# A change to a kernel

A Trainium2 kernel in raw Bass. Each change is traced through the code before it is run; then its result is given, and at the end why.

## The inputs

From the reference program:

~~~python
D_MODEL = 2048
BATCH = 1
SEQ = 256
DEPTH = 1
CTX_LEN = 256
GRID_W = 64
MIX_W = 2 * D_MODEL
SSD_W = MIX_W // 2
SSD_HEADS = 32
SSD_HEAD_DIM = SSD_W // SSD_HEADS
SSD_GROUPS = 8
SSD_STATE = 128
SSD_CHUNK = 128
CONV_W = 5
MLP_W = MIX_W - SSD_W
MLP_GROUPS = 16
MLP_GROUP_DIM = MLP_W // MLP_GROUPS
MLP_CHUNK = 128
GN = SSD_GROUPS * SSD_STATE
XBC_W = SSD_W + 2 * GN
DT_W = 2 * SSD_HEADS
IN_W = XBC_W + DT_W + SSD_W + 3 * MLP_W
EPS = 1e-6
DEPTH_2 = 2
N_EVEN = (DEPTH_2 + 1) // 2
N_ODD = DEPTH_2 // 2
A_HEAD_DIM = 64
A_HEADS = D_MODEL // 128
A_KV_HEADS = A_HEADS // 8
A_WIDTH = A_HEADS * A_HEAD_DIM
A_KV_WIDTH = A_KV_HEADS * A_HEAD_DIM
WINDOW = 128
A_BLOCK = 128
ROPE_THETA = 10000.0
B_HEAD_DIM = 128
B_HEADS = (D_MODEL // 2) // B_HEAD_DIM
B_WIDTH = B_HEADS * B_HEAD_DIM
B_CHUNK = 16
LB_FLOOR = 1e-30
C_HEAD_DIM = 128
C_HEADS = D_MODEL // C_HEAD_DIM
C_WIDTH = C_HEADS * C_HEAD_DIM
C_BLOCK = 128
EVEN_IN = sum(EVEN_SPLITS)
EVEN_MIX = A_WIDTH + B_WIDTH
def setup_inputs(seed=0):
    out = dict(first_inputs(seed))
    for name, value in second_inputs(seed + 1).items():
        if name != "x":
            out[name + "_2"] = value
    return out
def setup_inputs(seed=0):
    import zlib
    import numpy as np
    out = dict(_drawn_inputs(seed))
    spreads = {}
    factors = {'ctx': 4.622,
     'c_ctx': 4.426,
     'b_ada': 4.169,
     'g_post': 3.173,
     'conv_b': 8.0,
     'd_skip': 5.058,
     'g_ssd': 4.526,
     'g_v': 8.0,
     'b_s': 5.33,
     'g_mlp': 4.696,
     'ln_even_2': 4.652,
     'q_norm_a_2': 8.0,
     'k_norm_a_2': 8.0,
     'sinks_a_2': 7.825,
     'g_norm_b_2': 7.903,
     'ln_odd_2': 5.619}
    for name, (base, spread) in spreads.items():
        noise = np.random.default_rng([zlib.crc32(name.encode()), seed]).standard_normal(out[name].shape)
        drawn = base * np.exp(spread * noise) if base else spread * noise
        out[name] = __import__('jax').numpy.asarray(drawn.astype(out[name].dtype))
    for name, factor in factors.items():
        out[name] = (out[name] * factor).astype(out[name].dtype)
    return out
~~~

## The kernel

This version passes the check below. Parts that the changes do not touch are left out, as marked.

~~~python
import numpy as np
import concourse.bass as bass
from concourse import mybir
from contextlib import ExitStack
F32 = mybir.dt.float32
F32R = mybir.dt.float32r
ALU = mybir.AluOpType
ACT = mybir.ActivationFunctionType
AX = mybir.AxisListType
P = 128
D = 2048
KT = D // P
# ... lines 13 to 15 left out
NCOL = 512
UPC = 8
# ... lines 18 to 25 left out
IN_W = XBC_W + DT_W + 4 * SSD_W
# ... lines 27 to 75 left out
    return base, np.stack(lev, 1).astype(f).reshape(P, 8 * P)
PHASES = [
    ("B0", 1, "wide", 512), ("BD", 1, "pair", 320), ("B1", 1, "half", 256), ("X", 4, "wide", 512), ("C", 2, "feat", 512),
    ("V", 4, "tok", 512), ("U", 4, "tok", 512), ("M", 4, "tok", 512), ("S", 4, "tok", 512),
    ("O1", 8, "tok2", 512),
    ("BF0", 1, "feat", 512), ("BQ0", 1, "pile", 512), ("BF1", 1, "pile", 512), ("BQ1", 1, "pile", 512),
    ("AK", 1, "tok", 256), ("AQ", 2, "tok", 512), ("BI", 2, "tok", 512), ("BG", 2, "tok", 512), ("AG", 2, "tok", 512),
    ("O2", 4, "tok", 512),
    ("CQ0", 1, "feat", 512), ("CK0", 1, "pile", 512), ("CV0", 1, "tok", 512),
    ("CR", 9, "quad", 512), ("CG", 4, "tok", 512), ("O3", 4, "tok", 512),
]
AW4 = 4
PREFIX = [("ada", 0, v) for v in range(AW4)]
PREFIX += [("cols", 0, 0), ("ada", 1, 0), ("half", 0, 0), ("ada", 1, 1), ("ada", 1, 2), ("w", 0, 0), ("ada", 1, 3), ("cols", 1, 0), ("w", 0, 1)]
for _e in range(2, UPC - 1):
    PREFIX += [("ada", _e, v) for v in range(AW4)] + [("w", 0, 2 * _e - 2), ("cols", _e, 0), ("w", 0, 2 * _e - 1)]
PREFIX += [("ada", UPC - 1, v) for v in range(AW4)] + [("w", 0, m) for m in range(12, 16)]
LOADS = [x for x in PREFIX if x[0] == "ada"]
for _m in range(16):
    _at = len([x for x in PREFIX[:PREFIX.index(("w", 0, _m))] if x[0] in ("ada", "w")])
    LOADS.insert(max(AW4, _at - (4 if _m < 14 else 0)), ("w", 0, _m))
EARLY, RING = 3, 7
def ada_slot(n):
    return n if n < EARLY else EARLY + (n - EARLY) % RING
def ada_uses(n):
    return len([m for m in range(n + 1) if ada_slot(m) == ada_slot(n)])
def tellers(ph, mode, j):
    banks = banks_of(ph, mode, j)
    return banks[0:4:2] if mode == "pile" or mode == "quad" and j % 3 < 2 else banks[:-1]
X1_ORDER = [(0, 0), (0, 1), (1, 0), (1, 1), (0, 2), (1, 2), (0, 3), (1, 3)]
X1_DONE = [1 + max(n for n, (_, p) in enumerate(X1_ORDER) if p == q) for q in range(4)]
GATE_BEAT = [-13, -11, -9, -7, -3] + [19 + (19 * n) // 13 for n in range(27)]
O1_ORDER = [(0, 1), (1, 1), (0, 0), (1, 0), (2, 1), (3, 1), (2, 0), (3, 0)]
O1_LAST = {r: n for n, (r, g) in enumerate(O1_ORDER) if not g}
GSUM_BEAT = [GATE_BEAT[8 * q + 7] for q in range(4)]
PAIR0 = {"BQ0": 1, "BF1": 1, "BQ1": 1, "AK": 1, "CK0": 1, "CV0": 1, "CG": 1, "O3": 1}
def pair_of(ph, j):
    if ph == "CR":
        return j // 3 % 2
    return (j + PAIR0.get(ph, 0)) % 2
def banks_of(ph, mode, j):
    if mode == "wide":
        return [0, 1, 2, 3]
    if mode == "half":
        return [0, 1]
    if mode == "pair":
        return []
    if mode == "tok2":
        r, g = O1_ORDER[j]
        return [] if g else [2 * (r % 2), 2 * (r % 2) + 1]
    if mode == "pile" or mode == "quad" and j % 3 < 2:
        x = 2 * pair_of(ph, j)
        return [x, x + 1, 2 - x, 3 - x]
    return [2 * pair_of(ph, j), 2 * pair_of(ph, j) + 1]
LEV0, LEV1 = 20, 38
HEAD_BEAT = 66
HGRN_BEAT = 68
TURN_BEAT = (96, 97, 98, 99, 101, 103, 105, 106)
_users = sorted([(HEAD_BEAT + 4 * (h // 2), "scores", h) for h in range(A_H)] + [(HGRN_BEAT + 4 * g, "hgrn", g) for g in range(4)]
# ... lines 135 to 141 stand in the diff
    s = 2 ** (l - 1)
    return a.rearrange("p (n s) -> p n s", s=2 * s)[:, :, s:2 * s]
def later(a, l):
    return a.rearrange("p (n s) -> p n s", s=2 ** (l - 1))
def level(a, l, up):
    s = 2 ** (l - 1)
    return a.rearrange("p h (n s) -> p (h n) s", s=2 * s)[:, :, up * s:(up + 1) * s]
def two_blocks_kernel(nc, ins, out):
    chunk0, c = {}, 0
    before, told = {}, {}
    uses, tells = [0] * 4, [0] * 4
    for name, n, mode, _ in PHASES:
        chunk0[name] = c
        for j in range(n):
            before[name, j], told[name, j] = list(uses), list(tells)
            for b in banks_of(name, mode, j):
                uses[b] += 1
            for b in tellers(name, mode, j):
                tells[b] += 1
        c += n
    mode_of = {name: mode for name, _, mode, _ in PHASES}
    ncol_of = {name: ncol for name, _, _, ncol in PHASES}
    names = [name for name, *_ in PHASES]
    count_of = {name: n for name, n, _, _ in PHASES}
    def next_ncol(name, j):
        if j + 1 < count_of[name]:
            return ncol_of[name]
        k = names.index(name) + 1
        return ncol_of[names[k]] if k < len(names) else None
    base = nc.sbuf_base
    base = (base + 31) // 32 * 32
    def at(name, kb, shape, dt=F32):
        t = nc.alloc_sbuf_tensor_at(name, shape, dt, offset=base + int(kb * 1024))
        return t
    RAW = at("raw", 0, [P, 4, 2, NCOL])
    RAW7 = at("raw_first", 128, [P, RING, 4, 2, 256])
    RAW3 = at("raw_early", 48, [P, EARLY, 4, 2, 256])
    ada_raw = lambda n: RAW3[:, n] if n < EARLY else RAW7[:, ada_slot(n) - EARLY]
    WHI = at("w_hi", 16, [P, 4, 2, NCOL], F32R)
    WLO = at("w_lo", 32, [P, 4, 2, NCOL], F32R)
    pile = lambda w: w.rearrange("p k n -> p (k n)").rearrange("p (k n) -> p k n", k=4)
    HBOTH = at("h_both", 48, [P, 2, 2, KT, SEQ], F32R)
    HHI, HLO = HBOTH[:, 0], HBOTH[:, 1]
    kb = 192
    CON = at("con", kb, [P, NCONST]); kb += NCONST * 4 / 1024
    VT = at("vec_t", kb, [P, 4, P]); kb += 2
    BCS = at("bc_small", kb, [P, 160]); kb += 0.625
    kb += 0.5
    MOD = at("mod", kb, [P, 6, KT]); kb += 0.375
    ADAV = at("ada_v", kb, [P, 48, 2]); kb += 0.375
    STAT = at("stat", kb, [P, 64]); kb += 0.25
    DTV = at("dt", kb, [P, 4, 64]); kb += 1
    ACS = at("acs", kb, [P, 3, NT, 64]); kb += 1.5
    WCX = at("w_ctx", kb, [P, NT, 64]); kb += 0.5
    ART = at("acs_rows", kb, [64, SEQ]); kb += 1
    assert kb * 1024 + base <= nc.sbuf_usable_end, kb
    con = lambda n, r=P: CON[0:r, CAT[n]:CAT[n] + dict(CONST)[n]]
    vec = lambda n, k, w=1: VT[:, VEC[n][0], VEC[n][1] + k:VEC[n][1] + k + w]
    XT = at("x_T", 80, [P, 2, KT, SEQ])
# ... lines 201 to 206 left out
    SC = at("c_wide", 190, [P, KT, 32])
# ... lines 208 to 222 left out
    V = at("v", 64, [P, NT, D])
    T = at("t", 96, [P, NT, D])
# ... lines 225 to 235 left out
    GHI = at("g_hi", 112, [P, KT, SEQ], F32R)
    GLO = at("g_lo", 128, [P, KT, SEQ], F32R)
# ... lines 238 to 296 left out
    with ctx:
# ... lines 298 to 321 left out
        t_ok, gate_ok, gate_free, tsq_ok, tstd_ok, tn_ok, h_turned, h_hi, h_lo = (sem(n) for n in (
            "t_ok", "gate_ok", "gate_free", "tsq_ok", "tstd_ok", "tn_ok", "h_turned", "h_hi", "h_lo"))
        yg_ok, ysq_ok, ystd_ok, yn_ok = (sem(n) for n in (
            "yg_ok", "ysq_ok", "ystd_ok", "yn_ok"))
        gg_done, gg_ok, osq_ok, o_ok, ostd_ok, x_ok = (sem(n) for n in (
            "gg_done", "gg_ok", "osq_ok", "o_ok", "ostd_ok", "x_ok"))
# ... lines 328 to 345 left out
        def full(eng, ph, j, b, i=0, step=1):
            if b == banks_of(ph, mode_of[ph], j)[-1]:
                last = 2 * UPC - 1 if ph == "B0" else (chunk0[ph] + j + 1) * UPC
                eng.wait_ge(unit_used, last if isinstance(i, int) and i == 0 else i * (step * UPC) + last)
            elif b not in tellers(ph, mode_of[ph], j):
                eng.wait_ge(unit_used, (chunk0[ph] + j) * UPC + UPC // 2)
# ... lines 352 to 378 left out
        def split_steps(eng, one, ph, c, j, mid, evict, last=False, before_evict=3, start=3):
            n, nn = ncol_of[ph], next_ncol(ph, j)
            for u in range(3, UPC):
# ... lines 382 to 385 left out
            for u in range(before_evict):
                if not last:
                    one(c + 1, u, nn)
                if UPC + u in mid:
                    mid[UPC + u]()
            evict()
        @block.sync
        def _(sp):
# ... lines 394 to 407 left out
            def load(ph, c, j, src, col, n, kt0=0, side=None):
                if not isinstance(c, int):
                    col = sp.snap(col)
                for u in range(UPC):
                    sp.wait_ge(lo_ready, c * UPC + u - 3)
                    k = (kt0 + 2 * u) % (w_of[src].shape[1])
# ... lines 414 to 417 left out
            def load_pile(c, src, col):
                for u in range(UPC):
                    sp.wait_ge(lo_ready, c * UPC + u - 3)
# ... lines 421 to 454 left out
            cO = chunk0["O1"]
            for j, (r, g) in enumerate(O1_ORDER):
# ... lines 457 to 459 left out
                load("O1", cO + j, 0, "w_out", r * NCOL, NCOL, kt0=KT * g, side=lambda u: gate_load(8 * j + u))
# ... lines 461 to 473 left out
            for j in range(4):
                load("O2", j + chunk0["O2"], 0, "w_out_even_2", j * NCOL, NCOL, kt0=8)
# ... lines 476 to 493 left out
        def _(pe):
            def passes(l, r):
                return ((l[0], r[0]), (l[0], r[1]), (l[1], r[0]))
            def unit(ph, c, u, pair, first, last, kt0=0, mode=None, turn=0, m=None, free={}, ts=range(NT), kks=range(2), mid={}):
                mode, n = mode_of[ph] if mode is None else mode, ncol_of.get(ph, NCOL)
                if kks[-1]:
                    pe.wait_ge(lo_ready, (c * UPC + u if m is None else m) + 1)
                s = (u if m is None else m) % 4
                done = []
                if mode in ("wide", "half", "pair"):
                    bank = SB[1:3] if mode == "pair" else ACC
                    for b in range(4 if mode == "wide" else 2):
                        if b in free:
                            pe.wait_ge(acc_free[b], free[b])
                        for kk in kks:
# ... lines 509 to 511 left out
                            for x, (l, r) in enumerate(passes(w, h)):
                                o = nc.tensor.matmul(bank[b][:].rearrange("p (a t) -> p a t", a=2), l, r,
                                                     start=first and kk == 0 and x == 0, stop=last and kk == 1 and x == 2)
# ... lines 515 to 517 left out
                    if mode == "pair":
                        if m == 1:
                            pe.wait_ge(mod_ok, 2)
                        for kk in range(2):
                            kt = 2 * u + kk
                            w = WHI[:, s, kk, 256:384]
                            nc.tensor.matmul(SB[0][:].rearrange("p (a t) -> p a t", a=2), w, HHI[:, :, kt, :],
                                             start=first and kk == 0, stop=last and kk == 1, skip_group_check=True)
                            o = nc.tensor.matmul(SB[0][0:64, :].rearrange("p (a t) -> p a t", a=2), w[:, 0:64], HLO[:, :, kt, :],
                                                 start=False, stop=last and kk == 1, skip_group_check=True)
                        done = [(0, o)]
                elif mode == "feat":
                    for b4 in range(4):
                        b = 2 * pair + b4 // 2
                        for kk in range(2):
# ... lines 533 to 535 left out
                            for m, (l, r) in enumerate(passes(w, h)):
                                o = nc.tensor.matmul(ACC[b][:, (b4 % 2) * SEQ:(b4 % 2 + 1) * SEQ], l, r,
                                                     start=first and kk == 0 and m == 0 and b4 % 2 == 0,
                                                     stop=last and kk == 1 and m == 2, skip_group_check=True)
                        if b4 % 2:
                            done.append((b, o))
                elif mode == "pile":
                    for i in range(2):
                        b = 2 * ((pair + u // 4) % 2) + i
# ... lines 545 to 555 left out
                else:
                    for t in ts:
                        b = 2 * pair + t
                        for kk in range(2):
                            kt = (2 * u + kk + turn) % KT
                            h = tuple(H[:, kt, t * P:(t + 1) * P] for H in left(kt0))
                            w = (WHI[:, s, kk, 0:n], WLO[:, s, kk, 0:n])
                            for m, (l, r) in enumerate(passes(h, w)):
                                o = nc.tensor.matmul(ACC[b][:, 0:n], l, r, start=first and kk == 0 and m == 0,
                                                     stop=last and kk == 1 and m == 2)
                        done.append((b, o))
                if last and mode != "pile":
# ... lines 568 to 570 left out
            def left(kt0):
                return {0: (HHI[:, 0], HLO[:, 0]), KT: (GHI, GLO), 1: (HHI[:, 1], HLO[:, 1])}[kt0]
            def chunk(ph, c, j, i=0, hooks={}, kt0=0, first=True, last=True, pair=None, mode=None, turn=0, ahead={}, split=False):
                mode = mode_of[ph] if mode is None else mode
                pair = pair_of(ph, j) if pair is None else pair
                for u in range(4 if split else UPC):
                    free = {}
                    if mode == "pile" and u % 4 == 0:
                        free = {b: before[ph, j][b] for b in banks_of(ph, mode_of[ph], j)[u // 2:u // 2 + 2]}
                    elif u == 0 and first:
                        for b in banks_of(ph, mode_of[ph], j + 2 if mode == "tok2" else j):
                            n = before[ph, j][b]
                            if n or not isinstance(i, int):
                                if mode in ("wide", "half"):
                                    free[b] = i + n
                                else:
                                    pe.wait_ge(acc_free[b], i + n)
                    lastu = last and u == UPC - 1
                    if u in ahead:
                        ahead[u]()
                    done = unit(ph, c, u, pair, first and u == 0, lastu, kt0, mode, turn, free=free)
                    done[-1][1].then_inc(unit_used, 1)
                    if u in hooks:
                        hooks[u]()
                if split:
                    for t in range(NT):
                        for u in range(4, UPC):
                            done = unit(ph, c, u, pair, False, u == UPC - 1, kt0, mode, turn, ts=(t,))
                            if t:
                                done[-1][1].then_inc(unit_used, 1)
                            if t == 0 and u in hooks:
                                hooks[u]()
# ... lines 603 to 627 left out
            for kind, r, u in PREFIX:
# ... lines 629 to 637 left out
                else:
                    pe.wait_ge(h_ok, u // 2 * 2 + 2)
                    kks = (1,) if u == 0 else range(2)
                    mid = {0: lambda: ada_turn(UPC - 1)} if u == 12 else {}
# ... lines 642 to 700 left out
            hk = {1: turn_dt, 5: lambda: turn_ctx_b(0, 0), 7: lambda: turn_ctx_b(0, 1)}
            chunk("B1", chunk0["B1"], 0, hooks=hk)
            X0, C0 = chunk0["X"], chunk0["C"]
            hk = {4 + cb: (lambda cb=cb: turn_ctx_b(1, cb)) for cb in range(4)}
            hk[1] = lambda: turn_ctx_b(0, 2)
            hk[3] = lambda: (pe.wait_ge(dtr_ok, 1), turn_ctx_b(0, 3))
            hk[4] = lambda: turn_ctx_b(1, 0)
            hk[7] = lambda: (turn_ctx_b(1, 3), pe.wait_ge(t_free, 8), cums())
            chunk("X", X0, 0, hooks=hk)
            chunk("X", X0 + 1, 1, hooks={
                4 + cb: (lambda cb=cb: (pe.wait_ge(cums_ok, 6), turn_x(8 + cb, cb))) for cb in range(4)})
            with pe.Fori(0, 2) as i:
                hk = {4 + cb: (lambda cb=cb: ((pe.wait_ge(st_free, i * 2 + 1 + cb) if cb < 2 else None),
                                              turn_x(i * 4 + 12 + cb, cb))) for cb in range(4)}
                hk[2] = lambda: states(i)
                chunk("X", i + (X0 + 2), 2, i=i, hooks=hk)
            hk = {4 + cb: (lambda cb=cb: ((pe.wait_ge(st_free, 5 + cb) if cb < 2 else None), turn_x(20 + cb, cb)))
                  for cb in range(3)}
            hk[2] = lambda: states(2)
            chunk("C", C0, 0, hooks=hk)
            chunk("C", C0 + 1, 1, hooks={0: lambda: turn_x(23, 3), 4: lambda: states(3)})
# ... lines 722 to 748 left out
                    o.then_inc(yo_done, 1)
            def ssd_y(g, r):
                pe.wait_ge(m_ok, g * 4 + r + 1)
                if g and r == 0:
                    pe.wait_ge(y_ok, g)
                for t in range(NT):
                    for k in range(NT):
                        for c in (0, 64):
                            o = nc.tensor.matmul(SB[2][c:c + 64, t * 256 + r * HD:t * 256 + (r + 1) * HD],
                                                 MM[:, r % 2, k, t * P + c:t * P + c + 64],
                                                 XH[:, k, bass.ds(g * 256 + r * HD, HD)], start=k == 0, stop=k == NT - 1,
                                                 tile_position=(0, c))
                o.then_inc(y_done, 1)
            def ssd_hooks(g):
                return {0: lambda: ssd_cb(g), 3: lambda: ssd_y(g, 0), 4: lambda: ssd_y(g, 1),
                        5: lambda: ssd_y(g, 2), 6: lambda: ssd_y(g, 3)}
            cV, cU, cM, cS, cO = (chunk0[n] for n in ("V", "U", "M", "S", "O1"))
            chunk("V", cV, 0)
            chunk("V", cV + 1, 1)
            chunk("V", cV + 2, 2)
            chunk("V", cV + 3, 3)
            chunk("U", cU, 0, hooks={7: lambda: [mix(x) for x in range(4)]})
            chunk("U", cU + 1, 1, hooks={1: lambda: [mix(x) for x in range(4, 8)]})
            chunk("U", cU + 2, 2, hooks=ssd_hooks(0))
            chunk("U", cU + 3, 3, hooks=ssd_hooks(1))
            for i in range(2):
                chunk("M", i * 2 + cM, 0, i=i, hooks=ssd_hooks(i * 2 + 2))
                chunk("M", i * 2 + (cM + 1), 1, i=i, hooks=ssd_hooks(i * 2 + 3))
            chunk("S", cS, 0, hooks=ssd_hooks(6))
            chunk("S", cS + 1, 1, hooks=ssd_hooks(7))
            def gate_rows(q):
                pe.wait_ge(gate_used, q * 8 + 8)
                if q == 0:
                    pe.wait_ge(h_lo, 32)
                nc.tensor.matmul(SB[q][:], con("one"), GAC[:, q % 2, :], start=True, stop=True).then_inc(gg_done, 1)
            def turn_half(src, ok, n_ok, x, k0, prior):
                b = x % 4
                pe.wait_ge(ok, n_ok)
                if x >= 4:
                    pe.wait_ge(h_lo, 16 * k0 + 2 * (x - 3))
                else:
                    pe.wait_ge(prior[0], prior[1])
                for k in range(2):
                    for t in range(NT):
                        kt = 2 * x + k
                        o = nc.tensor.transpose(SB[b][:, k * SEQ + t * P:k * SEQ + (t + 1) * P], src[:, t, kt * P:(kt + 1) * P], con("ident"))
                o.then_inc(h_turned, 1)
            def gate_beats(j):
                def beat(b):
                    for q in range(4):
                        if b == GSUM_BEAT[q]:
                            gate_rows(q)
                return {u: (lambda u=u: beat(8 * j + u)) for u in range(UPC)}
            chunk("S", cS + 2, 2, hooks={7: lambda: turn_half(T, tn_ok, 2, 0, 0, (y_ok, 8))})
            hk = {u: (lambda u=u: turn_half(T, tn_ok, 2, u + 1, 0, (y_ok, 8))) for u in range(7)}
            chunk("S", cS + 3, 3, hooks=hk)
            pe.wait_ge(h_lo, 16)
            for j, (r, g) in enumerate(O1_ORDER):
# ... lines 807 to 815 stand in the diff
                def ahead(u):
                    for x in turns.get(u, ()):
                        turn_head(L, x)
                    pe.wait_ge(h_lo, 16 * (L + 2) + 2 * u + 2)
                chunk(ph, c, 0, ahead={u: (lambda u=u: ahead(u)) for u in range(UPC)})
            def rstd_rows(L):
                pe.wait_ge(rstd_ok, L + 1)
                pe.wait_ge(h_lo, 16 * (L + 3))
                for t in range(NT):
                    o = nc.tensor.matmul(SB[3][:, t * P:(t + 1) * P], ST3[:, 12 + t:13 + t].to_broadcast([P, P]), con("ident"),
                                         start=True, stop=True)
                o.then_inc(rb_done, 1)
            def att_level(hb, l):
                n = hb * 9 + l
                if l == 0:
                    pe.wait_ge(ki_ok, hb + 1)
                    pe.wait_ge(bq_ok, hb + 1)
                    pe.wait_ge(h_lo, 48)
                else:
                    pe.wait_ge(wl_ok, 8 * hb + l)
                if n >= 2:
                    hb_, l_ = divmod(n - 2, 9)
                    pe.wait_ge(*((aw_ok, hb_ + 1) if l_ == 8 else (at_ok, 8 * hb_ + l_ + 1)))
                for h in range(4):
                    if l == 8:
                        o = nc.tensor.matmul(SB[2 * (n % 2)][:, h * P:(h + 1) * P], KI[:, hb, h, 0:P],
                                             QD[:, hb, h, P:], start=True, stop=True)
                        continue
                    for k in range(NT):
                        sl = slice(k * P, (k + 1) * P)
                        if l == 0:
                            o0 = (h % 2) * 256 + k * P
                            o = nc.tensor.matmul(SB[2 * (n % 2) + h // 2][:, o0:o0 + P], KI[:, hb, h, sl], BQ_[:, hb, h, sl],
                                                 start=True, stop=True)
                        else:
                            o0 = (2 * h + k) * 64
                            for c in (0, 64):
                                o = nc.tensor.matmul(later(SB[2 * (n % 2)][c:c + 64, o0:o0 + 64], l),
                                                     KI[:, hb, h, k * P + c:k * P + c + 64],
                                                     right(QD[:, hb, h, sl], l), start=True, stop=True,
                                                     tile_position=(0, c))
                o.then_inc(at_done, 1)
            def turn_q(n):
                pe.wait_ge(rope_ok, (1, 1, 2, 3, 3)[n])
                pe.wait_ge(at_ok, 16)
                pe.wait_ge(aw_ok, 2)
                if n >= 4:
                    pe.wait_ge(qt_ok, n - 3)
                for y in range(2):
                    for t in range(NT):
                        pair = 2 * (n - (n > 2)) + y
                        src = KD[:, t, y].rearrange("p c e -> p (c e)") if n == 2 else AQ[:, t, pair * P:(pair + 1) * P]
                        o = nc.tensor.transpose(SB[n % 4][:, y * SEQ + t * P:y * SEQ + (t + 1) * P], src, con("ident"))
                o.then_inc(aq_turned, 1)
            def side_bank(n):
                pe.wait_ge(qt_ok, 5)
                if n >= 2:
                    pe.wait_ge(side_free, n - 1)
# ... lines 874 to 949 left out
            C2 = chunk0["BF0"]
            beats2 = lambda c: {u: (lambda u=u: side2(8 * c + u)) for u in range(UPC)}
            head_chunk(0, "BF0", C2, {0: (0, 1), 1: (2, 3), 2: (4, 5), 3: (6, 7)})
            cc = 1
            for ph in ("BQ0", "BF1", "BQ1", "AK", "AQ", "BI", "BG", "AG"):
                for j in range(count_of[ph]):
                    chunk(ph, C2 + cc, j, hooks=beats2(cc))
                    cc += 1
            chunk("O2", C2 + cc, 0, kt0=1, turn=8, hooks=beats2(cc),
                  ahead={u: (lambda u=u: pe.wait_ge(y2_lo, 2 * u + 2)) for u in range(UPC)})
            for j in range(1, 4):
                chunk("O2", C2 + cc + j, j, kt0=1, turn=8,
                      hooks={u + 1: (lambda u=u: turn_head(1, u)) for u in range(6)} if j == 3 else {})
            def stick_scores(h):
                pe.wait_ge(qk_ok, 4 * (h // 4) + 4)
                pe.wait_ge(h_lo, 64)
# ... lines 966 to 1000 left out
            def side3(b):
# ... lines 1002 to 1008 left out
                for x in range(8):
                    if b == TURN3_BEAT[x]:
                        turn_y3(x)
            C3 = chunk0["CQ0"]
            beats3 = lambda cc: {u: (lambda u=u: side3(8 * cc + u)) for u in range(UPC)}
            head_chunk(1, "CQ0", C3, {3: (6, 7)})
            chunk("CK0", C3 + 1, 0, hooks={1: lambda: rstd_rows(1)})
            chunk("CV0", C3 + 2, 0)
            for j in range(9):
                chunk("CR", C3 + 3 + j, j, mode="tok" if j % 3 == 2 else "pile", hooks=beats3(3 + j))
            for j in range(4):
                chunk("CG", C3 + 12 + j, j, hooks=beats3(12 + j))
            chunk("O3", C3 + 16, 0, kt0=KT, hooks=beats3(16),
                  ahead={u: (lambda u=u: pe.wait_ge(y2_lo, 16 + u + 1)) for u in range(UPC)})
            for j in range(1, 4):
                chunk("O3", C3 + 16 + j, j, kt0=KT, split=j == 3)
        @block.scalar
        def _(act):
            seq = Seq(act, act_seq)
            def hi(c, u, n):
                act.wait_ge(raw_in[u % 4], (c * 2 + (u // 4 + 1)) * 16)
                if not (isinstance(c, int) and c * UPC + u < 4):
                    act.wait_ge(unit_used, c * UPC + (u - 3))
# ... lines 1032 to 1056 left out
            def evict_pair():
                act.wait_ge(unit_used, 2 * UPC)
# ... lines 1059 to 1132 left out
            for e in range(UPC):
# ... lines 1134 to 1231 left out
            cV, cU, cM, cS, cO = (chunk0[n] for n in ("V", "U", "M", "S", "O1"))
# ... lines 1233 to 1246 left out
            split_steps(act, hi, "S", cS, 0, ssd_mid(6), H(gate_out, "S", 0, 0, 8))
            split_steps(act, hi, "S", cS + 1, 1, ssd_mid(7), H(gate_out, "S", 1, 0, 10))
# ... lines 1249 to 1274 left out
            split_steps(act, hi, "S", cS + 2, 2, {3: H(squares, T, t_ok, 8, 32, tsq_ok),
                                                  5: lambda: (root(tstd_ok, 40), y_squares(0))},
                        H(gate_out, "S", 2, 0, 12))
# ... lines 1278 to 1281 left out
            split_steps(act, hi, "S", cS + 3, 3, mid, H(gate_out, "S", 3, 0, 14))
            sqrt_table()
            hi(cO, 3, NCOL)
            y_squares(3)
            hi(cO, 4, NCOL)
            root(ystd_ok, 52)
            for u in range(5, 8):
                hi(cO, u, NCOL)
            for u in range(3):
                hi(cO + 1, u, NCOL)
# ... lines 1292 to 1294 left out
            def o_out(r, ts=range(NT)):
                for t in ts:
                    b = 2 * (r % 2) + t
                    acc_wait("O1", O1_LAST[r], b)
                    if r or t:
                        act.wait_ge(osq_ok, 2 * r + t)
                    act.activation(DUMP[:], ACC[b][:], ACT.Square,
                                   accum_out=STAT[:, 16 + 4 * t + r:17 + 4 * t + r]).then_inc(osq_ok, 1)
            split_steps(act, hi, "O1", cO + 1, 1, {u: H(half_hi, HHI[:, 0], "g_ssd", u - 3, 1) for u in range(3, 11)}, nothing)
            for j in range(2, 8):
                r, g = O1_ORDER[j]
                mid = {4: lower_bound_exp} if j == 2 else {}
                if j < 7:
                    split_steps(act, hi, "O1", cO + j, j, mid, nothing if g else H(o_out, r))
                else:
                    split_steps(act, hi, "O1", cO + j, j, mid, lambda: (sqrt_table(), o_out(3, (0,))),
# ... lines 1311 to 1314 left out
            C2 = chunk0["BF0"]
            hi(C2, 0, NCOL)
            o_root(0)
            hi(C2, 1, NCOL)
            hi(C2, 2, NCOL)
# ... lines 1320 to 1332 left out
            hi(C2, 3, NCOL)
            for x in range(4):
                first_half(x)
            hi(C2, 4, NCOL)
            first_half(4)
            first_half(5)
            hi(C2, 5, NCOL)
            first_half(6)
            first_half(7)
            hi(C2, 6, NCOL)
            hi(C2, 7, NCOL)
            in_squares(0, 0)
            hi(C2 + 1, 0, NCOL)
            in_squares(0, 1)
            in_squares(0, 2)
            hi(C2 + 1, 1, NCOL)
# ... lines 1349 to 1477 left out
            split2 = lambda ph, cc, j, evict: split_steps(
                act, hi, ph, C2 + cc, j, {u: (lambda u=u: side2(8 * cc + u)) for u in range(3, 11)}, evict)
            hi(C2 + 1, 2, NCOL)
# ... lines 1481 to 1495 left out
            for j in range(1, 4):
                mid = {u + 5: H(second_half, u) for u in range(6)} if j == 3 else {}
                mid[4] = H(in_squares, 1, j - 1)
                split_steps(act, hi, "O2", C2 + 13 + j, j, mid, nothing)
# ... lines 1500 to 1547 left out
            def side3(b):
# ... lines 1549 to 1553 left out
                for x in range(8):
                    if b == TURN3_BEAT[x] + 4:
# ... lines 1556 to 1565 left out
            for j in range(4):
                split_steps(act, hi, "O3", C3 + 16 + j, j, {u: (lambda u=u: side3(8 * (16 + j) + u)) for u in range(3, 11)},
                            nothing, last=j == 3)
        @block.vector
        def _(dve):
            seq = Seq(dve, dve_seq)
            def lo(c, u, n):
                dve.wait_ge(hi_ready, c * UPC + (u + 1))
                dve.tensor_tensor(WLO[:, u % 4, :, 0:n], RAW[:, u % 4, :, 0:n],
                                  WHI[:, u % 4, :, 0:n].bitcast(F32), ALU.subtract).then_inc(lo_ready, 1)
# ... lines 1576 to 1672 left out
            def first_lo(m):
                if m % 2 == 0:
                    lo(m // UPC, m % UPC, NCOL)
# ... lines 1676 to 1689 left out
            for e in range(1, UPC - 1):
# ... lines 1691 to 1733 left out
            def weigh(k, first=False):
                dve.wait_ge(t_free, k * 4 + 12)
                if not first:
# ... lines 1737 to 1855 left out
                    dve.wait_ge(gate_free, n + 4)
                    dve.sem_inc(s, 2)
            cV, cU, cM, cS, cO = (chunk0[n] for n in ("V", "U", "M", "S", "O1"))
            split_steps(dve, lo, "V", cV, 0, {5 + cb: H(conv, 28 + cb, 28 + cb, cb, False) for cb in range(4)}, nothing)
            split_steps(dve, lo, "V", cV + 1, 1, {}, nothing)
            split_steps(dve, lo, "V", cV + 2, 2, {}, nothing)
            split_steps(dve, lo, "V", cV + 3, 3, {}, nothing)
            mean = H(mean_root, v_ok, 8, 16, 24, vstd_ok)
            split_steps(dve, lo, "U", cU, 0, {3: both(mean, H(invert, vstd_ok, 24), H(v_norm, 0)), 4: H(v_norm, 1),
                                              5: H(v_norm, 2), 6: H(v_norm, 3)}, H(u_out, 0))
            split_steps(dve, lo, "U", cU + 1, 1, {}, H(u_out, 1))
            split_steps(dve, lo, "U", cU + 2, 2, ssd_mid(0), H(u_out, 2))
            split_steps(dve, lo, "U", cU + 3, 3, ssd_mid(1), H(u_out, 3))
            with dve.Fori(0, 2) as i:
                seq.enter(i, 20)
                for j in range(2):
                    split_steps(dve, lo, "M", i * 2 + (cM + j), j, ssd_mid(i * 2 + (2 + j)),
                                H(gated, T, "M", i * 2 + j, i * 4 + 2 * j, t_ok))
                seq.leave(2)
            split_steps(dve, lo, "S", cS, 0, ssd_mid(6), H(gated, Y, "S", 0, 8, yg_ok))
            split_steps(dve, lo, "S", cS + 1, 1, ssd_mid(7), H(gated, Y, "S", 1, 10, yg_ok))
            def t_norm():
                mean_root(tsq_ok, 8, 32, 40, tstd_ok)
                invert(tstd_ok, 40)
                for t in range(NT):
                    dve.tensor_scalar(T[:, t], T[:, t], STAT[:, 42 + t:43 + t], None, ALU.mult).then_inc(tn_ok, 1)
            def half_lo(dst, hi_t, gname, x, k0):
                for k in range(2):
                    kt = 2 * x + k
                    dve.wait_ge(h_hi, 16 * k0 + 2 * x + 2)
                    dve.scalar_tensor_tensor(dst[:, kt, :], SB[x % 4][:, k * SEQ:(k + 1) * SEQ], vec(gname, kt),
                                             hi_t[:, kt, :].bitcast(F32), ALU.mult, ALU.subtract).then_inc(h_lo, 1)
            split_steps(dve, lo, "S", cS + 2, 2, gate_beats(-2, {5: t_norm}), H(gated, Y, "S", 2, 12, yg_ok))
            mid = gate_beats(-1, {u: H(half_lo, GLO, GHI, "g_mlp", u - 3, 0) for u in range(3, 11)})
            split_steps(dve, lo, "S", cS + 3, 3, mid, H(gated, Y, "S", 3, 14, yg_ok))
            lo(cO, 3, NCOL)
            lo(cO, 4, NCOL)
            mean_root(ysq_ok, 8, 44, 52, ystd_ok)
            lo(cO, 5, NCOL)
            invert(ystd_ok, 52)
            for t in range(NT):
                dve.tensor_scalar(Y[:, t], Y[:, t], STAT[:, 54 + t:55 + t], None, ALU.mult).then_inc(yn_ok, 1)
                lo(cO, 6 + t, NCOL)
            for u in range(3):
                lo(cO + 1, u, NCOL)
            def lower_bound_start():
                lb = vec("lower_bounds_2", 0, 8)
                dve.tensor_tensor(LBC[:, 5], lb, lb, ALU.subtract).then_inc(lb_sem, 1)
            def lower_bound():
                dve.wait_ge(lb_sem, 2)
                seq(dve.reciprocal(LBC[:, 0], LBC[:, 5]))
                seq(dve.tensor_tensor(LBC[:, 1], LBC[:, 0], LBC[:, 5], ALU.mult))
                seq(dve.tensor_tensor(LBC[:, 0], LBC[:, 1], LBC[:, 1], ALU.subtract))
                seq(dve.tensor_scalar(LBC[:, 1], LBC[:, 0], -1.0, 1.0, ALU.mult, ALU.add))
                seq(dve.tensor_scalar(LBC[:, 5], LBC[:, 0], LB_FLOOR, None, ALU.max))
                dve.tensor_tensor(LBC[:, 2], LBC[:, 5], LBC[:, 0], ALU.subtract).then_inc(lb_sem, 1)
                dve.wait_ge(lb_sem, 3)
            def o_part(r, ts=range(NT)):
# ... lines 1914 to 1920 stand in the diff
                    else:
# ... lines 1922 to 1927 stand in the diff
            for j in range(2, 8):
                r, g = O1_ORDER[j]
                more = {3: lower_bound_start, 5: lower_bound} if j == 2 else {}
                evict = nothing if g else H(o_part, r) if j < 7 else H(o_part, 3, (0,))
                split_steps(dve, lo, "O1", cO + j, j, gate_beats(j, more), evict, before_evict=3 if j < 7 else 0)
            def o_mean(t):
                dve.wait_ge(osq_ok, 7 + t)
                seq(dve.tensor_reduce(STAT[:, 56 + t:57 + t], STAT[:, 16 + 4 * t:20 + 4 * t], AX.X, ALU.add))
                dve.tensor_scalar(STAT[:, 56 + t:57 + t], STAT[:, 56 + t:57 + t], 1.0 / D, EPS, ALU.mult,
                                  ALU.add).then_inc(ostd_ok, 1)
            def o_invert(t):
                dve.wait_ge(ostd_ok, 2 * t + 2)
                seq(dve.reciprocal(STAT[:, 58 + t:59 + t], STAT[:, 58 + t:59 + t]))
            def x_part(n):
                t, q = X1_ORDER[n]
                s_ = slice(q * NCOL, (q + 1) * NCOL)
                dve.scalar_tensor_tensor(X1[:, t, s_], O[:, t, s_], STAT[:, 58 + t:59 + t], XR[:, t, s_],
                                         ALU.mult, ALU.add).then_inc(x_ok, 1)
            def rstd(L):
                dve.wait_ge(nsq_ok, 8 * L + 12)
                seq(dve.tensor_reduce(ST3[:, 14:16], ST3[:, 0:8].rearrange("p (t q) -> p t q", t=NT), AX.X, ALU.add))
                dve.tensor_scalar(ST3[:, 8:10], ST3[:, 14:16], 1.0 / D, EPS, ALU.mult, ALU.add).then_inc(nrt_ok, 1)
                dve.wait_ge(nrt_ok, 2 * L + 3)
                dve.reciprocal(ST3[:, 12:14], ST3[:, 10:12]).then_inc(rstd_ok, 1)
            def rstd_rows(L):
                dve.wait_ge(rb_done, L + 1)
                seq(dve.tensor_copy(RB[:], SB[3][:, 0:SEQ]))
            twice = RB[:].unsqueeze(1).to_broadcast([P, 2, SEQ])
            C2 = chunk0["BF0"]
            first_half = lambda x: half_lo(HLO[:, 0], HHI[:, 0], "ln_even_2", x, 2)
            o_mean(0)
            lo(C2, 0, NCOL)
            o_invert(0)
# ... lines 1961 to 1973 stand in the diff
            x_part(5)
            lo(C2, 3, NCOL)
            first_half(2)
            first_half(3)
            x_part(6)
            x_part(7)
            lo(C2, 4, NCOL)
            first_half(4)
            first_half(5)
            lo(C2, 5, NCOL)
            first_half(6)
            first_half(7)
            lo(C2, 6, NCOL)
            lo(C2, 7, NCOL)
            def feat_scale(ph, dst, n):
                for y in range(2):
                    b = 2 * pair_of(ph, 0) + y
                    full(dve, ph, 0, b)
                    dve.tensor_tensor(dst[:, 2 * y:2 * y + 2, :], ACC[b][:].rearrange("p (h t) -> p h t", h=2), twice,
                                      ALU.mult).then_inc(fs_ok, 1)
                    dve.wait_ge(fs_ok, n + y + 1)
                    dve.sem_inc(acc_free[b], 1)
            def pile_out(ph, j, dst, y, tmp, done_, n, scale=1.0):
                banks = banks_of(ph, mode_of[ph], j)[2 * y:2 * y + 2]
                for i, b in enumerate(banks):
                    full(dve, ph, j, b)
                    halves = ACC[b][:].rearrange("p (a t) -> p a t", a=2)
                    dve.scalar_tensor_tensor(tmp[:, i], halves, scale, twice, ALU.mult, ALU.mult).then_inc(acc_free[b], 1)
                for i, b in enumerate(banks):
                    dve.wait_ge(acc_free[b], before[ph, j][b] + 1)
                    o = dve.tensor_tensor(dst[:, 2 * y + i, :], tmp[:, i, 0], tmp[:, i, 1], ALU.add)
                o.then_inc(done_, 1)
                dve.wait_ge(done_, n)
            def pile_scale(ph, dst, n, y):
                pile_out(ph, 0, dst, y, TMP2, fs_ok, n + y + 1)
            def cst(r, hb, h):
                return LBC[:, r, 4 * hb + h:4 * hb + h + 1]
            def bf_key(hb):
                dve.wait_ge(sig_ok, hb + 1)
                for h in range(4):
                    dve.tensor_scalar(KI[:, hb, h], KI[:, hb, h], cst(1, hb, h), cst(2, hb, h), ALU.mult, ALU.subtract)
                    o = dve.tensor_scalar(FG[:, hb, h], FG[:, hb, h], cst(1, hb, h), cst(5, hb, h), ALU.mult, ALU.add)
                o.then_inc(ki_ok, 1)
            def block_f(hb, l):
                if l == 1:
                    return FG[:, hb].rearrange("p h t -> p (h t)")
                n = 2 * SEQ >> (l - 2)
                o = 2 * (2 * SEQ - n)
                return TOT[:, hb].rearrange("p h t -> p (h t)")[:, o:o + n]
            def q_decay(hb):
                dve.wait_ge(bq_ok, hb + 1)
                dve.wait_ge(ki_ok, hb + 1)
                dve.tensor_tensor(QD[:, hb], BQ_[:, hb], FG[:, hb], ALU.mult).then_inc(wl_ok, 1)
                f = block_f(hb, 1).rearrange("p (n e) -> p n e", e=2)
                dve.tensor_tensor(block_f(hb, 2).unsqueeze(2), f[:, :, 0:1], f[:, :, 1:2], ALU.mult)
            def level_up(hb, l):
                dve.wait_ge(at_done, hb * 9 + l + 1)
                dve.wait_ge(wl_ok, hb * 8 + l)
# ... lines 2032 to 2211 left out
            split2 = lambda ph, cc, j, evict, half=nothing: split_steps(
                dve, lo, ph, C2 + cc, j, {u: (lambda u=u: (side2(8 * cc + u), half() if u == 7 else None)) for u in range(3, 11)}, evict)
            lo(C2 + 1, 0, NCOL)
            lo(C2 + 1, 1, NCOL)
            rstd(0)
            lo(C2 + 1, 2, NCOL)
# ... lines 2218 to 2232 left out
            split_steps(dve, lo, "O2", C2 + 16, 3, {u + 5: H(second_half, u) for u in range(6)}, H(residual, 3))
# ... lines 2234 to 2285 left out
            def side3(b):
# ... lines 2287 to 2293 left out
                for x in range(8):
                    if b == TURN3_BEAT[x] + 4:
# ... lines 2296 to 2304 left out
            split3 = lambda ph, cc, j, evict, last=False, half=nothing: split_steps(
                dve, lo, ph, C3 + cc, j, {u: (lambda u=u: (side3(8 * cc + u), half() if u == 7 else None)) for u in range(3, 11)}, evict, last)
# ... lines 2307 to 2317 left out
            for j in range(4):
                split3("O3", 16 + j, j, H(result, j), last=j == 3)
        @block.gpsimd
        def _(pool):
# ... lines 2322 to 2337 left out
            def group(g, first=False):
                if not first:
# ... lines 2340 to 2394 left out
def unit_layouts(w_ada, w_in):
    lay = np.ascontiguousarray
    ada = w_ada[:, :2 * D].reshape(AW4, 4, P, 2, UPC, 256).transpose(4, 0, 2, 1, 3, 5)
    gate = w_ada[:, 2 * D:].reshape(UPC, 2, P, 4, NCOL).transpose(3, 0, 2, 1, 4)
    first = w_in.reshape(UPC, 2, P, IN_W).transpose(0, 2, 1, 3)
    odd = np.concatenate([first[..., SSD_W + NCOL:SSD_W + NCOL + 256], first[..., XBC_W:XBC_W + DT_W]], -1)
    return {"ada_units": lay(ada).reshape(UPC * AW4, P, 2048), "gate_units": lay(gate).reshape(32, P, 2 * NCOL),
            "w_even": lay(first[..., SSD_W:SSD_W + NCOL]), "w_odd": lay(odd)}
# ... lines 2403 to 2417 left out
~~~

## The check

Each version is built for the chip and then run in the instruction-level simulator with its race detector on. The run must end, and the outputs must be finite and agree with the reference within bounds. A version can fail by a data race, a semaphore race, a deadlock, NaN or inf, wrong values, a read of memory that it has not written, or a refusal by the build. The simulator fills memory that was never written with NaN and refuses most reads of bytes that still belong to an earlier tile. The race detector takes semaphore waits and drains, with what follows from them, as order. Queue order serves between TensorE's matmuls and transposes, except in the row-tile case below; on another engine it does not order a compute instruction's write after an earlier compute instruction's read, whatever the distance. It also counts as data races, when nothing orders them, two engines on one PSUM bank and 32-partition quadrant, reads included; two matmuls from different row tiles of one tiling mode into one bank and quadrant; and two Pool instructions in which different Q7 cores both read or both write the same 16 partitions, the cores being counted from each operand's start partition. A wait on an engine's compute instruction covers its earlier compute instructions. Most reads of SBUF or PSUM bytes last written under another tensor's name are refused, padding included.

## Change 1, to the kernel above

~~~diff
--- before.py
+++ after.py
@@ -135,7 +135,7 @@
                 + [(b, "turn", x) for x, b in enumerate(TURN_BEAT)])
 SIDE_USER = {(kind, x): n for n, (_, kind, x) in enumerate(_users)}
 STICK_BEAT = 24
-TURN3_BEAT = (104, 106, 112, 116, 122, 124, 128, 129)
+TURN3_BEAT = (104, 106, 112, 116, 122, 124, 130, 131)
 _users = sorted([(STICK_BEAT + 6 * h + 6, "out", h) for h in range(C_H)] + [(b, "turn", x) for x, b in enumerate(TURN3_BEAT)])
 SIDE3_USER = {(kind, x): n for n, (_, kind, x) in enumerate(_users)}
 def right(a, l):
@@ -807,9 +807,8 @@
                 hk = gate_beats(j)
                 if j == 1:
                     hk = {u: (lambda u=u: turn_half(Y, yn_ok, 2, u, 1, (h_lo, 16))) for u in range(UPC)}
-                if j == 2:
-                    pe.wait_ge(h_lo, 32)
-                chunk("O1", cO + j, j, kt0=KT * g, first=bool(g), last=not g, pair=r % 2, hooks=hk, split=j == 7)
+                ahead = {u: (lambda u=u: pe.wait_ge(h_lo, 16 + 2 * u + 2)) for u in range(UPC)} if j == 2 else {}
+                chunk("O1", cO + j, j, kt0=KT * g, first=bool(g), last=not g, pair=r % 2, hooks=hk, ahead=ahead, split=j == 7)
             def turn_head(L, x):
                 turn_half(X1, x_ok, 8 + 2 * (x // 2) + 2 if L else X1_DONE[x // 2], x, L + 2, ((gg_ok, 4), (y2_lo, 16))[L])
             def head_chunk(L, ph, c, turns):
@@ -1914,7 +1913,6 @@
                 for t in ts:
                     b = 2 * (r % 2) + t
                     full(dve, "O1", O1_LAST[r], b)
-                    dve.wait_ge(osq_ok, 2 * r + t + 1)
                     s = slice(r * NCOL, (r + 1) * NCOL)
                     if r < 2:
                         dve.tensor_copy(O[:, t, s], ACC[b][:]).then_inc(o_ok, 1)
@@ -1922,6 +1920,7 @@
                         dve.wait_ge(gg_ok, r + 1)
                         dve.tensor_tensor(O[:, t, s], ACC[b][:], GG[:, s], ALU.mult).then_inc(o_ok, 1)
                     dve.wait_ge(o_ok, 2 * r + t + 1)
+                    dve.wait_ge(osq_ok, 2 * r + t + 1)
                     dve.sem_inc(acc_free[b], 1)
             split_steps(dve, lo, "O1", cO + 1, 1, {u: H(half_lo, HLO[:, 0], HHI[:, 0], "g_ssd", u - 3, 1) for u in range(3, 11)},
                         nothing)
@@ -1961,13 +1960,13 @@
             dve.wait_ge(x_in, 32)
             x_part(0)
             x_part(1)
-            lo(C2, 1, NCOL)
+            o_part(3, (1,))
             o_mean(1)
-            o_part(3, (1,))
             o_invert(1)
             x_part(2)
             x_part(3)
             first_half(0)
+            lo(C2, 1, NCOL)
             lo(C2, 2, NCOL)
             first_half(1)
             x_part(4)
~~~

### Trace

1. The hunks in order.
   - `TURN3_BEAT`: the last two entries go from 128, 129 to 130, 131. PE, ACT and DVE `side3` use them.
   - O1, j == 2 on PE: one `wait_ge(h_lo, 32)` becomes eight waits, `16 + 2 * u + 2`, through `ahead`. This touches HHI[:, 0] and HLO[:, 0].
   - `o_part` on DVE: `wait_ge(osq_ok, 2 * r + t + 1)` moves from before the read of `ACC[b]` to after the `o_ok` wait. This touches ACC banks 0 to 3, `osq_ok`, `o_ok` and `acc_free`.
   - DVE after O1: `o_part(3, (1,))` goes ahead of `o_mean(1)`, and `lo(C2, 1, NCOL)` falls behind `first_half(0)`.

2. Beats. Do the slot users change order? The "out" users stand at 24+6h+6, at most 120 for h = 15. Beats 130 and 131 still sort last and in the same order, so `SIDE3_USER` is unchanged. On PE they fall in O3 chunk 0 (cc 16, beats 128 to 135), as hooks after units 2 and 3. The ACT and DVE halves come at beats 134 and 135, mids 6 and 7. PE unit 6 waits `y2_lo` 23 and unit 7 waits 24.

3. Could that close a cycle? The turn of x = 6 is issued after unit 2, ahead of unit 6. Before mid 6, ACT issues `hi` of unit 6, which needs `unit_used` only through unit 3 of the chunk (c*8+3 counts units 0 to 2). Mid 7 follows `hi` of unit 7, needing four units. PE units 0 to 5 need halves only up to x = 5, at beat 128. No cycle shows; the bodies of `side3` are partly left out.

4. O1 j = 2 is (r, g) = (0, 0), with kt0 = 0, so `left(0)` is HHI[:, 0], HLO[:, 0]. Unit u reads kt 2u and 2u+1. `half_lo` with k0 = 1 and x = u brings `h_lo` to 16+2u+2. Unit 0 waits 18, unit 3 waits 24, unit 7 waits 32. Each count covers its two columns, and DVE's own `h_hi` wait covers the high part. `first` is False, so no bank wait goes missing. The first `gate_rows`, at GSUM_BEAT[0] = 21 (j = 2, u = 5), keeps its own `h_lo` 32 wait. These reads are ordered.

5. `o_part`. The other reader is ACT's `o_out`: `acc_wait("O1", O1_LAST[r], b)`, then `act.activation(DUMP[:], ACC[b][:], ACT.Square, ...).then_inc(osq_ok, 1)`. For r = 0, t = 0, b = 0, both engines may begin once O1 chunk 2 has finished. DVE now runs `full(...)`, then `tensor_copy(O[:, t, s], ACC[b][:])`, and only later waits `osq_ok` 1. Does something else place the DVE read after the ACT read?

6. DVE's `full` waits only on `unit_used`. Its preceding `lo(c + 1, 0..2)` wait on `hi_ready`, which ACT raises in `hi` before its `evict()`. So those waits cover ACT work preceding the Square, not the Square. The late `osq_ok` and `o_ok` waits protect `acc_free` only. In the opposite direction ACT waits on its own `osq_ok`, never on `o_ok` in the printed body. The pair on ACC[0], all four quadrants, is unordered.

7. A middle trip, r = 1, t = 1, b = 3: DVE's previous tail waits `osq_ok` 3, while the Square on bank 3 raises 4, so again it is unordered. With r >= 2 the DVE also waits `gg_ok` r+1, which is no release by the Square. The last trip, r = 3, t = 1, needs 8 and previously held 7. All these pairs are exposed.

8. Both accesses are reads, but that does not excuse them: the Trainium skill's page "PSUM — Partial Sum Buffer" says ScalarE and VectorE reads on one bank and quadrant at once raise the collision error, and can return wrong data. The check counts such unordered reads as a data race.

9. The last hunk. `o_mean(1)` needs `osq_ok` 8, already awaited in `o_part(3, (1,))`. `first_half(0)` needs ACT's half after `hi(C2, 3)`; the load for that unit waits `lo_ready` C2*8, and its `unit_used` wait is C2*8, both met without `lo(C2, 1)`. PE's turn 0 needs `x_ok` X1_DONE[0] = 3, given by `x_part(0..3)`, and precedes BF0 unit 0. No cycle appears in the printed lines; ACT lines 1311 to 1314 and 1320 to 1332 are left out.

10. Weighing: the beats, the per-unit waits and the reordering hold as far as printed. The ACT and DVE reads of ACC[b] lost their only order, starting at r = 0, on every run. The forecast is a data race reported as a PSUM bank conflict.

Verdict before the run: it fails with a data race (chance of passing: 3 in 100).

### Result

The version failed with a data race.

~~~text
PsumBankConflict: PSUM bank conflict (core 0): DVE READ(acc0) and the earlier Activation READ(acc0) both use PSUM bank 0, partitions 0-31, and nothing orders them: the earlier instruction is Activation instruction #678 and engine DVE is only synchronized with Activation instructions through #677.
Prior Instruction I-13852 : ACT Activation wait:S[acc_done0]>=16 out=[dt.float32@dump_109_set:[[512, 128], [1, 512]], dt.float32@stat_60_set+16:[[64, 128], [1, 1]]] in=[dt.float32@acc0_set:[[512, 128], [1, 512]], 0, 1, 0] func=ActivationFunctionType.Square  update:S[osq_ok]++1
Current Instruction I-17754 : DVE TensorCopy wait:S[acc_done0]>=16 out=[dt.float32@o_106_set:[[4096, 128], [1, 512]]] in=[dt.float32@acc0_set:[[512, 128], [1, 512]]]  update:S[o_ok]++1
~~~

## Trying a fix

Step 5 found this: the message's DVE TensorCopy and Activation Square on acc0 are `o_part` and `o_out`. DVE reaches Activation #677, while the Square is #678. The wait on `osq_ok` must again precede the read; one place serves every `r` and `t`.

~~~diff
--- before.py
+++ after.py
@@ -1914,4 +1914,5 @@
                     b = 2 * (r % 2) + t
                     full(dve, "O1", O1_LAST[r], b)
+                    dve.wait_ge(osq_ok, 2 * r + t + 1)
                     s = slice(r * NCOL, (r + 1) * NCOL)
                     if r < 2:
@@ -1921,5 +1922,4 @@
                         dve.tensor_tensor(O[:, t, s], ACC[b][:], GG[:, s], ALU.mult).then_inc(o_ok, 1)
                     dve.wait_ge(o_ok, 2 * r + t + 1)
-                    dve.wait_ge(osq_ok, 2 * r + t + 1)
                     dve.sem_inc(acc_free[b], 1)
             split_steps(dve, lo, "O1", cO + 1, 1, {u: H(half_lo, HLO[:, 0], HHI[:, 0], "g_ssd", u - 3, 1) for u in range(3, 11)},
~~~

Each DVE read of `ACC[b]` again follows the Square that raises `osq_ok` to `2 * r + t + 1`, and `acc_free` still follows both reads. The count is that of the passing kernel. The later beats, the per-unit `h_lo` waits and the moved `lo(C2, 1, NCOL)` stay and have not run past this message. Their printed waits are satisfiable; left-out ACT and `side3` lines are the remaining risk. Chance of passing: 88 in 100.

The patched version passed the check.

The run confirms that with the `osq_ok` wait again before the read the check finds no fault; the patched version was not run on a chip. The patch cures the fault. It gives up the whole `o_part` hunk, the DVE read of `ACC[b]` beginning before the Square ends. The other three hunks stay and passed together; none was tested alone. The forecast's remaining risk rested on left-out ACT and `side3` lines.

## Why change 1 failed

The check's rule decides: two engines on one PSUM bank and quadrant must be ordered, reads included. Before the change, `osq_ok`, raised as each Square completes, held back the DVE read; the late wait guarded only `acc_free`.

A chip can be harmed: the Trainium skill's PSUM page measures overlapping ScalarE and VectorE reads of one bank and quadrant as raising the collision error, mostly with wrong data. This kernel on a chip: not run.

The trace in hindsight. The forecast was right; steps 5 and 6 decided it.

Step 6, "DVE's `full` waits only on `unit_used`", is false for this pair. Bank 0 is in `tellers`, as `banks[:-1]` of [0, 1], so neither printed branch applies, and the message shows `acc_done0` at least 16. That branch is left out; the wait is on the matmuls either way. Its "preceding `lo(c + 1, 0..2)`" is right for this pair, at j = 2, but does not carry over to j = 7, where `before_evict` is 0.

Step 3 says "only through unit 3", but c*8+3 counts units 0 to 2, as its own bracket says.

Step 3 rests partly on left-out `side3` bodies, step 9 on left-out ACT lines; the patched version kept both hunks and passed, so neither closed a cycle there. Step 7 takes `gg_ok` as no order without its source printed. Its claim that the last pair, r = 3, t = 1, is exposed is not shown either: before it DVE also waits in `lo(C2, 0, NCOL)` and `o_invert(0)`, and those waits would order the read if ACT's `o_out` for t = 1, in left-out lines, comes before `hi(C2, 0, NCOL)` or `o_root(0)`. The failing run settles only the bank pair at r = 0, t = 0; the pair at r = 1, t = 1 is likely.

To carry over. When a semaphore wait moves past a PSUM access, check whether it was the only order against another engine's access to that bank and quadrant, reads included; a later wait that protects the bank's release does not order the two accesses.
